# A change to a kernel

A Trainium2 kernel in raw Bass. Each change is traced through the code before it is run; then its result is given, and at the end why.

## The inputs

From the reference program:

~~~python
D_MODEL = 1024
BATCH = 1
SEQ = 512
DEPTH = 1
CHUNK = 64
N_META = 16
EPS = 1e-6
POOL_WIDTH = 512
POOL_GROUPS = 4
POOL_GROUP_DIM = POOL_WIDTH // POOL_GROUPS
POOL_WINDOWS = (2, 4, 8, 16)
GLA_HEADS = 4
GLA_DK = 64
GLA_DV = 128
GLA_KEY = GLA_HEADS * GLA_DK
GLA_VAL = GLA_HEADS * GLA_DV
GLA_GATE_RANK = 16
GLA_TAU = 16.0
D_FF = 4 * D_MODEL
IN_SIZES = (POOL_WIDTH, GLA_KEY, GLA_KEY, GLA_VAL, GLA_VAL, GLA_GATE_RANK, D_MODEL, D_MODEL)
N_IN = sum(IN_SIZES)
IN_SPLITS = [int(s) for s in np.cumsum(IN_SIZES)[:-1]]
MEM_LEN = 256
D_MIX = D_MODEL
D_RWKV = D_MIX // 2
D_CONV = D_MIX - D_RWKV
RWKV_HEAD = 64
RWKV_HEADS = D_RWKV // RWKV_HEAD
CONV_WIDTH = 31
DECAY_LORA = 64
AAA_LORA = 64
MV_LORA = 32
GATE_LORA = 128
XA_HEADS = 4
XA_HEAD_DIM = D_MODEL // XA_HEADS
D_FF_2 = -(-8 * D_MODEL // (3 * 256)) * 256
RMS_EPS = 1e-6
LN_EPS = 1e-5
GN_EPS = 64e-5
DECAY_SCALE = math.exp(-0.5)
N_RWKV_COLS = 3 * D_RWKV + DECAY_LORA + AAA_LORA + GATE_LORA
def setup_inputs(seed=0):
    out = dict(first_inputs(seed))
    for name, value in second_inputs(seed + 1).items():
        if name != "x":
            out[name + "_2"] = value
    return out
def setup_inputs(seed=0):
    import zlib
    import numpy as np
    out = dict(_drawn_inputs(seed))
    spreads = {}
    factors = {'b_gate': 3.307, 'gla_norm': 2.672, 'conv_ln_b_2': 4.667, 'k_k_2': 5.777, 'lnx_b_2': 5.768}
    for name, (base, spread) in spreads.items():
        noise = np.random.default_rng([zlib.crc32(name.encode()), seed]).standard_normal(out[name].shape)
        drawn = base * np.exp(spread * noise) if base else spread * noise
        out[name] = __import__('jax').numpy.asarray(drawn.astype(out[name].dtype))
    for name, factor in factors.items():
        out[name] = (out[name] * factor).astype(out[name].dtype)
    return out
~~~

## The kernel

This version passes the check below. Parts that the changes do not touch are left out, as marked.

~~~python
import concourse.bass as bass
from concourse import mybir
from contextlib import ExitStack
import math
P = 128
UNIT = 2048
DECAY = math.exp(-0.5)
CSH = 12
VECS = [("norm_mix", 8), ("pool_scale", 4), ("b_gate", 2), ("gla_norm", 4), ("norm_ffn", 8), ("norm_final", 8),
        ("mem_norm_g_2", 8), ("norm_gains_2", 48), ("mu_first_2", 14), ("conv_w_2", 124), ("conv_b_2", 4),
        ("conv_ln_g_2", 4), ("conv_ln_b_2", 4), ("w0_2", 4), ("a0_2", 4), ("k_k_2", 4), ("k_a_2", 4),
        ("r_k_2", 4), ("lnx_g_2", 4), ("lnx_b_2", 4)]
# ... lines 13 to 21 stand in the diff
        if n == name:
            return c
        c += k
    raise KeyError(name)
P_ORDER = [12, 13, 4, 0, 8, 5, 1, 9, 6, 2, 10, 7, 3, 11]
def unit_list():
    u = []
    def t(tag, w, r0, nk, cols, width=128, kind="T"):
        u.append((tag, w, r0, nk, tuple(cols), width, kind))
    def pair(tag, w, c0, n, nk=8, r0=0):
        for i in range(n):
            t(tag, w, r0, nk, (c0 + 256 * i, c0 + 256 * i + 128))
    pair("a", "w_in", 0, 2)
    pair("k", "w_in", 768, 1)
    t("lr", "w_in", 0, 8, (2048,), 16)
    pair("q", "w_in", 512, 1)
    for i in range(2):
        t("v", "w_in", 0, 8, (1024 + 256 * i,), 256, "M")
# ... lines 40 to 56 left out
    for i in range(4):
        t("vm", "wkv_2", 0, 8, (1024 + 256 * i,), 256, "M")
# ... lines 59 to 70 left out
        self.eng, self.used, self.sem, self.val = eng, False, None, 0
class Bank:
    def __init__(self, ap):
        self.ap, self.free = ap, []
def program(nc, wstream, vecs, cf, cu, xT, metaT, memT, pmix, gup, wau, gupg, out, x2s):
# ... lines 76 to 78 left out
    with ctx:
        def sb(name, shape, dt=f32):
            return ctx.enter_context(nc.sbuf_tensor(name, shape, dt))
        raw = [sb(f"raw{i}", [P, UNIT]) for i in range(2)]
        WH = [sb(f"wh{i}", [P, UNIT], f32r) for i in range(2)]
        WL = [sb(f"wl{i}", [P, UNIT], f32r) for i in range(2)]
        V = sb("vecs_sb", [P, NV + 8])
        C = sb("cf_sb", [P, NCF])
        U = sb("cu_sb", [P, NCU], u8)
        mh = sb("mh", [P, 8, 16])
        muh = sb("muh", [P, 8, 16], f32r)
        mul_ = sb("mul", [P, 8, 16], f32r)
        msq = sb("msq", [P, 2, 16])
        mrs = sb("mrs", [P, 16])
# ... lines 93 to 96 left out
        sm = sb("sm", [P, 64])
        tn = sb("tn", [P, 64])
        dsm2 = sb("dsm2", [P, 16])
        cuts = [0, 8, 24, 34, 47, 55, 71]
        class Zone:
            def __init__(self, tag, dt):
                self.parts = []
                for a, b_ in zip(cuts, cuts[1:]):
                    pad = nc.sbuf_tensor(f"pad_{tag}{a}", [P, 512 * a], f32) if a else None
                    if pad:
                        pad.__enter__()
                    g = nc.sbuf_tensor(f"{tag}{a}", [P, 512 * (b_ - a)], dt)
# ... lines 109 to 119 left out
        sb("zone", [P, 512 * cuts[-1]])
        banks = [Bank(ctx.enter_context(nc.psum_tensor(f"ps{i}", [P, 512], f32))) for i in range(8)]
        def F(s, n=512):
            return ZF[:, s * 512:s * 512 + n]
        def R(s, n=512):
            return ZR[:, s * 512:s * 512 + n]
        def vec(name, i=0):
            c = vcol(name) + i
            return V[:, c:c + 1]
        def mat(name):
            i = MATS.index(name)
            return C[:, i * 128:(i + 1) * 128]
        def eps(i):
            return C[:, len(MATS) * 128 + i:len(MATS) * 128 + i + 1]
        def mask(name):
            i = MASKS.index(name)
# ... lines 136 to 143 stand in the diff
        dsem, dcount = {}, {}
        def flat(x):
            for y in x:
                if y is None:
                    continue
                if isinstance(y, (list, tuple)):
                    yield from flat(y)
                else:
                    yield y
        def op(eng, fn, *after):
            after = list(flat(after))
            for t in after:
                t.used = True
            tok = Tok(eng)
            Q[eng].append((after, fn, tok))
            return tok
        def pe(fn, *a):
            return op("pe", fn, *a)
        def act(fn, *a):
            return op("act", fn, *a)
        def dve(fn, *a):
            return op("dve", fn, *a)
        def pool(fn, *a):
            return op("pool", fn, *a)
        def dma(sem, dst, src, *after):
# ... lines 169 to 172 left out
            tok = op("sp", lambda e: e.dma_start(dst, src), *after)
            tok.eng, tok.sem, tok.val = "dma", dsem[sem], dcount[sem]
            return tok
        def A(out_, in_, fn, *after, scale=1.0, bias=0.0):
            return act(lambda e: e.activation(out_, in_, fn, bias=bias, scale=scale), *after)
        def copyA(out_, in_, *after, scale=1.0):
            return act(lambda e: e.activation(out_, in_, ACT.Copy, scale=scale), *after)
        def TT(out_, a, b, o, *after, eng="dve"):
            return op(eng, lambda e: e.tensor_tensor(out_, a, b, o), *after)
        def TS(out_, a, s1, o1, *after, s2=None, o2=None, eng="dve"):
            if o2 is None:
                return op(eng, lambda e: e.tensor_scalar(out_, a, s1, None, o1), *after)
            return op(eng, lambda e: e.tensor_scalar(out_, a, s1, s2, o1, o2), *after)
        def STT(out_, a, s, b, o1, o2, *after, eng="dve"):
            return op(eng, lambda e: e.scalar_tensor_tensor(out=out_, in0=a, scalar=s, in1=b, op0=o1, op1=o2), *after)
        def RCP(out_, a, *after):
            return dve(lambda e: e.reciprocal(out_, a), *after)
        def MM(out_, l, r, *after, start=True, stop=True):
            return pe(lambda e: e.matmul(out_, l, r, start=start, stop=stop), *after)
        def TR(out_, in_, idn, *after):
            return pe(lambda e: e.transpose(out_, in_, idn), *after)
        def rb(ap):
            return ap.bitcast(f32)
        def split(hi, lo, src, *after, eng="dve"):
            a = copyA(hi, src, *after)
            return [a, TT(lo, src, rb(hi), ALU.subtract, a, eng=eng)]
        def split_scaled(hi, lo, src, s, *after):
            a = copyA(hi, src, *after, scale=s)
            return [a, STT(lo, src, s, rb(hi), ALU.mult, ALU.subtract, a)]
        DB, MB = banks[:3], banks[3:]
        EPSV = EPSCOLS
        def powr(o_, *after):
            w = o_.shape[1]
            e_ = C[0:o_.shape[0], len(MATS) * 128 + len(EPSCOLS):len(MATS) * 128 + len(EPSCOLS) + w]
            return TT(o_, o_, e_, ALU.pow, TCF, *after, eng="pool")
        def spread(dst, o_, t, nt, free, pool_=None, rows=128):
            pool_ = DB if pool_ is None else pool_
            b = acq(pool_)
            for i in range(nt):
                t2 = MM(b.ap[:, i * 128:i * 128 + rows], o_[:, i:i + 1].to_broadcast([rows, 128]),
                        mat("ident")[0:rows, 0:rows], t, b.free)
            x = copyA(dst, b.ap[:, 0:(nt - 1) * 128 + rows], t2, free)
            rel(pool_, b, x)
            return x
        def acq(pool_):
            return pool_.pop(0)
        def rel(pool_, b, *toks):
            b.free = list(flat(toks))
            pool_.append(b)
        units = unit_list()
        offs, o = [], 0
        for u in units:
            offs.append(o)
            o += unit_size(u) * P
        wd, ws, wdone = {}, {}, {}
        nxt = [0]
        def wdma(n):
# ... lines 230 to 232 left out
            src = wstream[offs[n]:offs[n] + P * sz].rearrange("(p n) -> p n", n=sz)
            wd[n] = dma(f"w{n % 2}", raw[n % 2][:, 0:sz], src, ws.get(n - 2))
        def wsplit(n):
# ... lines 236 to 240 left out
            for a, b in cuts:
                h, l, r_ = WH[n % 2][:, a:b], WL[n % 2][:, a:b], raw[n % 2][:, a:b]
                t = copyA(h, r_, wd[n], wdone.get(n - 2))
                toks.append([t, TT(l, r_, rb(h), ALU.subtract, t, wdone.get(n - 2))])
# ... lines 245 to 258 left out
        def step_bg(n=None):
            for g_ in list(bgs):
                for _ in range(pace.get(g_, rate[0]) if n is None else n):
# ... lines 262 to 266 left out
        def drain_bg(*gs):
            while any(g_ in bgs for g_ in gs) if gs else bgs:
                step_bg(1)
        def tile_T(unit, j, xs, N, evac, meta=None):
# ... lines 271 to 273 left out
            mb = acq(DB) if meta else None
# ... lines 275 to 285 left out
            if meta:
                for k in range(nk):
# ... lines 288 to 290 left out
                    def go(e, lh=lh, ll=ll, xh=xh, xl=xl, k=k):
                        e.matmul(mb.ap[0:w, 0:16], lh, xh, start=(k == 0), stop=False)
                        e.matmul(mb.ap[0:w, 0:16], lh, xl, start=False, stop=False)
                        return e.matmul(mb.ap[0:w, 0:16], ll, xh, start=False, stop=(k == nk - 1))
                    last = pe(go, xt, mb.free if k == 0 else None)
            wdone[n] = last
            if meta:
                t, tm = evac(b.ap[0:w, 0:N], mb.ap[0:w, 0:16], last)
                rel(DB, b, t)
                rel(DB, mb, tm)
# ... lines 301 to 304 left out
        def pair_ko(unit, xs, N, meta=None):
# ... lines 306 to 320 left out
            for j in range(2 if meta else 0):
                mb = acq(MB)
                mbs.append(mb)
                for k in range(nk):
# ... lines 325 to 327 left out
                    def go(e, lh=lh, ll=ll, xh=xh, xl=xl, k=k, mb=mb):
                        e.matmul(mb.ap[0:w, 0:16], lh, xh, start=(k == 0), stop=False)
                        e.matmul(mb.ap[0:w, 0:16], lh, xl, start=False, stop=False)
                        return e.matmul(mb.ap[0:w, 0:16], ll, xh, start=False, stop=(k == nk - 1))
                    last = pe(go, xt, mb.free if k == 0 else None)
# ... lines 333 to 396 left out
        TCF = dma("cf", C[:, :], cf)
# ... lines 398 to 440 left out
        def bg_pool():
            for gi in range(4):
                src, tk = a_ap(gi), ta[gi]
                cur, width = src, 1
                for s in range(gi + 1):
                    n0 = 2 * width - 1
                    dst = F(47, 528) if s % 2 == 0 else ZF[:, 47 * 512 + 528:47 * 512 + 1056]
                    tk = TT(dst[:, n0:528], cur[:, n0:528], cur[:, n0 - width:528 - width], ALU.add, tk,
# ... lines 449 to 507 left out
        def bg_gla():
            tb = []
            Dm = [F(55 + i) for i in range(2)]
            for i in range(2):
# ... lines 512 to 514 left out
                ts = []
# ... lines 516 to 538 left out
            for l in range(7):
                if l < 6:
                    m = 32 >> l
                    fk = []
                    for i in range(2):
# ... lines 544 to 550 left out
                        t2 = TT(F(51 + i), Dm[i], F(27 + i), ALU.mult, t, tq[i], prevm, tb, eng="pool")
# ... lines 552 to 560 left out
                for tp_ in range(2):
                    bb_ = [acq(MB), acq(MB)]
                    for par in range(2):
                        lo = 64 * par
                        for tl_ in range(2):
                            cs = slice((2 * tp_ + tl_) * 128, (2 * tp_ + tl_ + 1) * 128)
# ... lines 567 to 578 left out
            for i in range(2):
# ... lines 580 to 582 left out
                t2 = copyA(sm[:, 8 * i:8 * i + 8].unsqueeze(2), v3[:, :, 63:64], t)
                t2 = A(sm[:, 8 * i:8 * i + 8], sm[:, 8 * i:8 * i + 8], ACT.Exp, t2, scale=1.0 / 16)
# ... lines 585 to 624 left out
            for c in range(7):
                b = acq(MB)
                r0 = 64 * (c % 2)
# ... lines 628 to 641 left out
            for h in range(4):
                i, hh = h // 2, h % 2
                b = acq(MB)
                for tt in range(4):
                    cs = slice(tt * 128, (tt + 1) * 128)
# ... lines 647 to 693 left out
        for uu in range(4):
            un = wunit("ga")
            for j in range(2):
                i = 2 * uu + j
                def ev(p, t, i=i):
                    T = TMP if i % 2 == 0 else TMP2
                    x = TT(T, p, RSTD, ALU.mult, t, trs, tg[i % 2])
                    s = A(T, T, ACT.Sigmoid, x)
                    tya[i] = TT(F(43 + i), F(43 + i), T, ALU.mult, s, tya[i], eng="pool")
# ... lines 703 to 757 left out
        for g_ in range(4):
            hs = []
            def ev_f(i, hid_free=hid_free, hs=hs):
                def ev(p, t):
                    T, T2 = F(56 + i % 2), F(58 + i % 2)
                    x = STT(T, p, 0.0, RSTD, ALU.max, ALU.mult, t, trs, fst[i % 2], tgb)
                    y = A(T2, T, ACT.Square, x, fst[i % 2])
# ... lines 765 to 799 left out
        cB, t2 = stB.cols(28, add=False)
        x = TT(cB, cB, cA, ALU.mult, t1, t2)
# ... lines 802 to 806 left out
        x2v = x2s.rearrange("(k p) t -> p k t", p=P)
        tx, tsp = [], []
        ZC = [ZF[:, 47 * 512 + 542 * i:47 * 512 + 542 * (i + 1)] for i in range(4)]
# ... lines 810 to 812 left out
        def ev_cv(i, j):
            def ev(p, t):
# ... lines 815 to 817 left out
                T = F(56 + i % 2)
                x = TT(T, p, RSTD, ALU.mult, t, trs, cgf[i % 2])
                s = A(T, T, ACT.Sigmoid, x)
                thc[i] = TT(ZC[i][:, 30:542], ZC[i][:, 30:542], T, ALU.mult, s, tcu[i], tcz[i])
# ... lines 822 to 825 left out
        for i in range(8):
            tx.append(STT(F(i), F(i), vec("norm_final", i), RA, ALU.mult, ALU.mult, tra, th[i]))
# ... lines 828 to 833 left out
        def taps(i, t0, t1, dst, eng):
            while thc[i] is None:
# ... lines 836 to 838 left out
            for tap in range(t0, t1):
                w = V[:, vcol("conv_w_2") + tap * 4 + i:vcol("conv_w_2") + tap * 4 + i + 1]
                src = ZC[i][:, tap:tap + 512]
                if tap == 0:
                    t = TS(dst, src, w, ALU.mult, thc[i], tcz, hid_free, s2=vec("conv_b_2", i), o2=ALU.add, eng=eng)
                elif tap == t0:
                    t = TS(dst, src, w, ALU.mult, thc[i], tcz, hid_free, fst, eng=eng)
                elif eng == "dve":
                    t = STT(dst, src, w, dst, ALU.mult, ALU.add, t)
                else:
                    z = tap % 2
                    m = copyA(tmps[z], src, thc[i], tcz, tf[z], pt[z], scale=w)
# ... lines 851 to 857 left out
        def bg_conv():
# ... lines 859 to 861 left out
            while "cp" not in state:
# ... lines 863 to 865 left out
            for i in range(4):
                t = MM(b.ap[:, :], mat("ones512"), CO[i], tc[i], b.free, start=(i == 0), stop=(i == 3))
# ... lines 868 to 880 left out
            for i in range(4):
                x = STT(CO[i], CO[i], vec("conv_ln_g_2", i), F(61), ALU.mult, ALU.mult, s, mt[i])
                x = TS(CO[i], CO[i], vec("conv_ln_b_2", i), ALU.add, x)
                T = F(56 + i % 2)
                g_ = A(T, CO[i], ACT.Sigmoid, x, cgf[i % 2])
                x = TT(F(47 + i), CO[i], T, ALU.mult, g_, x, tc)
# ... lines 887 to 889 left out
            D["cvdone"] = cvres
            state["conv"] = True
        D = {}
# ... lines 893 to 899 left out
            last_cv = tile_T(un, 1, xs2, 512, ev_cv(i, 1))
        wau_sb, gupg_sb = F(40), F(41)
        tw1 = dma("wau", wau_sb, wau, hid_free)
        tw2 = dma("gupg", gupg_sb, gupg, hid_free)
        ZB = [ZF[:, 42 * 512 + 520 * i:42 * 512 + 520 * i + 513] for i in range(2)]
        zfree = [dve(lambda e, i=i: e.memset(ZB[i][:, 0:1], 0.0), hid_free) for i in range(2)]
        zc = [0]
        slot_of = {**{i: 24 + i for i in range(12)}, 12: 36, 13: 37}
        hv = V[:, NV:NV + 8]
        thv = [TS(hv[:, 0:4], V[:, vcol("w0_2"):vcol("w0_2") + 4], 0.5, ALU.mult, xs2[7][2]),
               TS(hv[:, 4:8], V[:, vcol("a0_2"):vcol("a0_2") + 4], 0.5, ALU.mult, xs2[7][2])]
        tp = {}
        RO = [24, 25, 26, 27]
        KS = [28, 29, 30, 31]
        VS = [32, 33, 34, 35]
        def v4(x):
# ... lines 916 to 925 stand in the diff
            pv = [trs, tx, tsp]
            for hp in range(4):
                while not all(f in tp for f in (12, 13, hp, 4 + hp, 8 + hp)):
                    yield
                r_, Kk, v_ = F(RO[hp]), F(KS[hp]), F(VS[hp])
                z_ = hp % 2
                nBt, Kt, Vt, Pt = F(3 + z_), F(5 + z_), F([7, 52][z_]), F([2, 59][z_])
                dsm = dsm2[:, 8 * z_:8 * z_ + 8]
                b = acq(MB)
                t = MM(b.ap[:, :], wau_sb[0:64, hp * 128:(hp + 1) * 128], F(36)[0:64, :], tp[12], tw1, b.free)
                x = A(sg, b.ap[:, :], ACT.Tanh, t, pv, thv, bias=hv[:, hp:hp + 1], scale=0.5)
                rel(MB, b, x)
                b = acq(MB)
                t = MM(b.ap[:, :], wau_sb[64:128, hp * 128:(hp + 1) * 128], F(36)[64:128, :], b.free)
                y = A(at, b.ap[:, :], ACT.Tanh, t, pv, thv, bias=hv[:, 4 + hp:5 + hp], scale=0.5)
                rel(MB, b, y)
                x = TS(sg, sg, 0.5, ALU.mult, x, s2=0.5, o2=ALU.add)
                y = TS(at, at, 0.5, ALU.mult, y, s2=0.5, o2=ALU.add)
                yield
                tb = dve(lambda e: e.tensor_tensor_scan(TC, RS512, sg, 0.0, ALU.mult, ALU.add), x, TCU, pv)
                b3 = c64(TC)
                mid = b3[:, :, 31:32]
                while hp >= 2 and ("fin", hp - 2) not in D:
                    yield
                fz = D.get(("fin", hp - 2))
                z = TT(dsm.unsqueeze(2), b3[:, :, 63:64], mid, ALU.subtract, tb, fz)
                z = TT(dsm[:, 0:7].unsqueeze(2), dsm[:, 0:7].unsqueeze(2), b3[:, 1:8, 31:32], ALU.add, z)
                tD = A(dsm, dsm, ACT.Exp, z, scale=-DECAY)
                tdd = TT(c64(TD), b3, mid.to_broadcast([P, 8, 64]), ALU.subtract, tb, pv)
                yield
                q1 = TS(kkv, Kk, vec("k_k_2", hp), ALU.mult, tp[4 + hp], pv)
                q2 = A(TC, kkv, ACT.Square, q1, z, tdd)
                b = acq(MB)
                hs2 = c64(mat("blk"))[:, :, 0:1]
                for tt in range(4):
                    t = MM(b.ap[:, 2 * tt:2 * tt + 2], TC[:, tt * 128:(tt + 1) * 128], hs2, q2, b.free)
# ... lines 962 to 967 left out
                for tt in range(4):
                    for hh in range(2):
                        t = MM(b.ap[64 * hh:64 * hh + 64, tt * 128:(tt + 1) * 128],
                               nc_[:, 2 * tt + hh:2 * tt + hh + 1].to_broadcast([P, 64]), mat("ident"), q3, b.free)
                tkk = TT(kkv, kkv, b.ap[:, :], ALU.mult, t, q1)
                rel(MB, b, tkk)
                q4 = TS(TC, at, 1.0, ALU.subtract, y, t, s2=vec("k_a_2", hp), o2=ALU.mult)
                tkp = STT(kp, TC, 1.0, Kk, ALU.add, ALU.mult, q4, pv)
                yield
                q5 = STT(TC, r_, vec("r_k_2", hp), kp, ALU.mult, ALU.mult, tkp, tp[hp])
                b = acq(MB)
                t = MM(b.ap[:, :], mat("blk"), TC, q5, b.free)
                bon, tbon = b, t
                b = acq(MB)
                for tt in range(4):
                    cs = slice(tt * 128, (tt + 1) * 128)
                    t = TR(b.ap[:, cs], v_[:, cs], mat("ident"), tp[8 + hp], b.free)
                while z_ and "conv" not in state:
                    yield
                tVt = copyA(Vt, b.ap[:, :], t, fz, pv, D.get("cvdone") if z_ else None)
                rel(MB, b, tVt)
# ... lines 989 to 997 stand in the diff
                e3 = TT(nB, kkv, at, ALU.mult, tkk, y, pf)
                tnB = STT(nB, nB, -1.0, Kk, ALU.mult, ALU.mult, e3, e2)
                tKk = TT(Kk, kp, Kk, ALU.mult, tkp, tnB, e2)
                yield
                e4 = TT(TD, TD, sg, ALU.subtract, e1, e2, tdd)
                e4 = A(TD, TD, ACT.Exp, e4, scale=-DECAY)
                tP = TT(Pp, kkv, TD, ALU.mult, e4, tro, tkk)
                ttr = []
                for src, dst, tk in ((nB, nBt, tnB), (Kk, Kt, tKk), (Pp, Pt, tP)):
                    b = acq(MB)
                    for tt in range(4):
                        cs = slice(tt * 128, (tt + 1) * 128)
                        t = TR(b.ap[:, cs], src[:, cs], mat("ident"), tk, b.free)
                    x = copyA(dst, b.ap[:, :], t, fz, pf)
                    rel(MB, b, x)
                    ttr.append(x)
                    yield
                pv = [tP, tnB, tKk, tro, tBV, q5, tkp, e4, tD]
                D[("prep", hp)] = {"in": [tro, tP, tnB, tKk, tVt] + ttr, "nBt": nBt, "Pt": Pt, "Kt": Kt, "Vt": Vt, "ro": r_,
# ... lines 1017 to 1037 stand in the diff
                    b = acq(MB)
                    for tt in range(4):
# ... lines 1040 to 1119 stand in the diff
            Y1, M2, ND, SS = F(8), F(9), F(42), F(43)
            prev = None
            for hp in range(4):
                while ("head", hp, 0) not in D or ("head", hp, 1) not in D:
                    yield
                d = D[("prep", hp)]
                res = [D[("head", hp, 0)], D[("head", hp, 1)]]
                nBt, Kt, Vt, ro, dsm, tD = d["nBt"], d["Kt"], d["Vt"], d["ro"], d["dsm"], d["tD"]
                fz = [D["pdone"], prev]
                b = acq(MB)
                for hh in range(2):
                    r0 = 64 * hh
                    for tt in range(4):
                        cs = slice(tt * 128, (tt + 1) * 128)
                        t = MM(b.ap[r0:r0 + 64, cs], res[hh]["GH"][:, tt * 128:tt * 128 + 64], res[hh]["QT"][:, cs],
                               res[hh]["tGH"], res[hh]["tQT"], b.free)
                tY1 = TT(Y1, b.ap[:, :], ro, ALU.add, t, d["in"], fz)
# ... lines 1137 to 1140 left out
                for par in range(2):
                    c0 = 64 * par
                    n2 = 4 - par
                    for hh in range(2):
                        r0 = 64 * hh
                        for a_ in range(n2):
                            t = MM(bb_[par].ap[r0:r0 + 64, a_ * 64:(a_ + 1) * 64],
                                   res[hh]["GH"][c0:c0 + 64, a_ * 128:a_ * 128 + 64],
                                   nBt[c0:c0 + 64, a_ * 128 + r0:a_ * 128 + r0 + 64], bb_[par].free, d["in"])
                    one = []
                    for hh in range(2):
                        r0 = 64 * hh
                        idn = mat("ident")[r0:r0 + 64, r0:r0 + 64].unsqueeze(1).to_broadcast([64, n2, 64])
                        mv = M2[r0:r0 + 64, :].rearrange("p (a two b) -> p two a b", two=2, b=64)[:, par, 0:n2, :]
                        one.append(TT(mv, c64(bb_[par].ap[r0:r0 + 64, 0:64 * n2]), idn, ALU.add, t, fz))
                    rel(MB, bb_[par], one)
                    tl += one
# ... lines 1158 to 1160 left out
                for par in range(2):
                    c0 = 64 * par
                    n2 = 4 - par
                    for hh in range(2):
                        r0 = 64 * hh
                        for a_ in range(n2):
                            kc = slice(a_ * 128 + r0, a_ * 128 + r0 + 64)
                            o_ = bb_[par].ap[r0:r0 + 64, a_ * 64:(a_ + 1) * 64]
                            MM(o_, Kt[c0:c0 + 64, kc], Vt[c0:c0 + 64, kc], bb_[par].free, stop=False)
                            t = MM(o_, nBt[c0:c0 + 64, kc], res[hh]["GH"][c0:c0 + 64, a_ * 128 + 64:a_ * 128 + 128],
                                   start=False)
                    nv = ND.rearrange("p (a two b) -> p two a b", two=2, b=64)[:, par, 0:n2, :]
                    dv = dsm.rearrange("p (a two) -> p two a", two=2)[:, par, 0:n2].unsqueeze(2).to_broadcast([P, n2, 64])
                    x = TT(nv, c64(bb_[par].ap[:, 0:64 * n2]), dv, ALU.mult, t, tD, fz)
                    rel(MB, bb_[par], x)
                    tN.append(x)
                yield
                tS = dve(lambda e: e.memset(SS[:, 0:64], 0.0), fz)
                tS = [tS, dve(lambda e: e.tensor_copy(SS[:, 64:128], ND[:, 0:64]), tN, fz)]
                for c in range(1, 7):
                    b = acq(MB)
                    for hh in range(2):
                        r0 = 64 * hh
                        t = MM(b.ap[r0:r0 + 64, 0:64], M2[r0:r0 + 64, c * 64:(c + 1) * 64],
                               SS[r0:r0 + 64, c * 64:(c + 1) * 64], b.free, tS, tl)
                    tS = STT(SS[:, (c + 1) * 64:(c + 2) * 64], b.ap[:, 0:64], dsm[:, c:c + 1],
# ... lines 1187 to 1190 left out
                for hh in range(2):
                    r0 = 64 * hh
                    for tt in range(4):
                        cs = slice(tt * 128, (tt + 1) * 128)
                        o_ = b.ap[r0:r0 + 64, cs]
                        MM(o_, Vt[:, tt * 128 + r0:tt * 128 + r0 + 64], res[hh]["RT"][:, cs], b.free, res[hh]["tRT"],
                           stop=False)
                        MM(o_, res[hh]["GH"][:, tt * 128 + 64:tt * 128 + 128], res[hh]["QT"][:, cs], start=False, stop=False)
                        for c in (2 * tt, 2 * tt + 1):
                            t = MM(b.ap[r0:r0 + 64, c * 64:(c + 1) * 64], SS[r0:r0 + 64, c * 64:(c + 1) * 64],
                                   Y1[r0:r0 + 64, c * 64:(c + 1) * 64], tS, tY1, start=False, stop=(c % 2 == 1))
                yy, T1 = M2, ND
                ty = copyA(yy, b.ap[:, :], t)
                rel(MB, b, ty)
                D[("fin", hp)] = [t, tS]
                yield
                b = acq(MB)
                t = MM(b.ap[:, :], mat("blk64"), yy, ty, b.free)
# ... lines 1209 to 1213 left out
                hs2 = c64(mat("blk64"))[:, :, 0:1]
                for tt in range(4):
                    t = MM(b.ap[:, 2 * tt:2 * tt + 2], T1[:, tt * 128:(tt + 1) * 128], hs2, t2_, b.free)
# ... lines 1217 to 1220 left out
                t4_ = TS(yy, yy, vec("lnx_g_2", hp), ALU.mult, t1_, t2_)
                yield
                b = acq(MB)
                for tt in range(4):
                    for hh in range(2):
                        t = MM(b.ap[64 * hh:64 * hh + 64, tt * 128:(tt + 1) * 128],
                               gc[:, 2 * tt + hh:2 * tt + hh + 1].to_broadcast([P, 64]), mat("ident"), x, b.free)
# ... lines 1228 to 1230 left out
                t = MM(b.ap[:, :], gupg_sb[:, hp * 128:(hp + 1) * 128], F(37), tp[13], tw2, b.free)
                t4_ = STT(yy, yy, vec("lnx_b_2", hp), d["BV"], ALU.add, ALU.add, t4_, d["tBV"])
                t4_ = TT(yy, yy, b.ap[:, :], ALU.mult, t4_, t)
                rel(MB, b, t4_)
                s = split(R(RO[hp]), R(KS[hp]), yy, t4_, tY1, d["in"])
                yr[hp] = (R(RO[hp]), R(KS[hp]), s)
# ... lines 1237 to 1240 left out
        for uu in range(7):
            un = wunit("p")
            for j in range(2):
                f = P_ORDER[oi]
                oi += 1
                def ev(p, t, f=f):
# ... lines 1247 to 1252 left out
                    w = STT(F(slot_of[f]), dd, vec("mu_first_2", f), z[:, 1:513], ALU.mult, ALU.add, y, x, hid_free)
# ... lines 1254 to 1261 left out
        D["pdone"] = [last_p, zfree]
        rate[0] = 3
        while DB:
# ... lines 1265 to 1268 left out
        hd = [D[("head", 2, 0)]["tGH"], D[("head", 2, 1)]["tGH"], D[("prep", 3)]["in"]]
        ch = [R(16), R(17), R(60), R(38)]
        cat = [(ch[i], R(47 + i), split(ch[i], R(47 + i), F(47 + i), cvres[i], hd)) for i in range(4)] + yr
        allrw = [p_[2] for p_ in yr] + [D[("fin", 3)]]
        txr = [dma(f"x{i}", F(i), x2v[:, i, :], tsp, allrw) for i in range(8)]
        tx = list(txr)
        def residual(ys, yt, gi, tx, t, nxt_slots, nxt_g, wfree, stat_next):
            outp = []
            for i in range(8):
                a = STT(ys[i], ys[i], vec("norm_gains_2", 8 * gi + i), RSTD, ALU.mult, ALU.mult, t, yt[i])
# ... lines 1279 to 1288 left out
        for uu in range(4):
            un = wunit("wo2")
            for j in range(2):
                i = 2 * uu + j
                def ev(p, t, i=i):
                    x = copyA(YS[i], p, t, allrw)
# ... lines 1295 to 1298 left out
        tmr = dma("mem", mraw.rearrange("p (k t) -> p k t", t=256), memT.rearrange("(k p) t -> p k t", p=P), allrw)
# ... lines 1300 to 1302 left out
        for k in range(8):
            src = mraw[:, k * 256:(k + 1) * 256]
            ks = slice((k % 2) * 256, (k % 2) * 256 + 256)
            hi, lo = R(32 + k // 2)[:, ks], R(mlo[k // 2])[:, ks]
            s = split_scaled(hi, lo, src, vec("mem_norm_g_2", k), tmr, allrw)
            mst.add(src, tmr)
# ... lines 1309 to 1345 left out
        def bg_att():
            prf = [None, None]
            ptfree = [None, None]
            def scores(h):
                z = h % 2
                tpr = []
                for tt in range(4):
                    b = acq(MB)
                    for d in range(2):
                        t = MM(b.ap[:, 0:256], QS[2 * h + d][:, tt * 128:(tt + 1) * 128], km_ap[2 * h + d],
# ... lines 1356 to 1370 left out
            for h in range(5):
                if h < 4:
                    while tqq[2 * h] is None or tqq[2 * h + 1] is None:
# ... lines 1374 to 1382 left out
                for mt in range(2):
                    b = acq(MB)
                    for tt in range(4):
                        src = F(24 + 2 * z + tt // 2)[:, (tt % 2) * 256 + mt * 128:(tt % 2) * 256 + mt * 128 + 128]
                        t = TR(b.ap[:, tt * 128:(tt + 1) * 128], src, mat("ident"), tpr, b.free)
                    x = copyA(PT[mt], b.ap[:, :], t, ptfree[z], last_o2)
# ... lines 1389 to 1392 left out
                for d in range(2):
                    b = acq(MB)
                    for mt in range(2):
                        t = MM(b.ap[:, :], vm_ap[mt][g_][:, d * 128:(d + 1) * 128], PT[mt], tt_, tvm, b.free,
# ... lines 1397 to 1407 left out
        def ev_q(i):
            def ev(p, t):
                tqq[i] = STT(QS[i], p, 1.0 / 16, RSTD, ALU.mult, ALU.mult, t, trs3, tx)
# ... lines 1411 to 1424 left out
        for uu in range(4):
            un = wunit("xo")
            for j in range(2):
                i = 2 * uu + j
                def ev(p, t, i=i):
                    x = copyA(YS[i], p, t, last_att)
# ... lines 1431 to 1442 left out
        for g_ in range(3):
            nt = 8 if g_ < 2 else 6
            hs = []
            def ev_g(i, j, dn_free=dn_free, hs=hs):
                T, T2 = F(56 + i % 2), F(58 + i % 2)
                def ev0(p, t):
                    x = TT(T, p, RSTD, ALU.mult, t, trs4, fst[i % 2], tx)
                    y = A(T2, T, ACT.Sigmoid, x, fst[i % 2])
                    y = TT(T, T, T2, ALU.mult, x, y, eng="pool")
                    fst[i % 2] = y
                    return x
                def ev1(p, t):
                    x = TT(T2, p, RSTD, ALU.mult, t, fst[i % 2])
                    y = TT(T, T, T2, ALU.mult, x, fst[i % 2], eng="pool")
                    s = split(R(32 + i), R(40 + i), T, y, dn_free, eng="pool")
# ... lines 1458 to 1470 left out
            for uu in range(4):
                un = wunit("dn")
                for j in range(2):
                    i = 2 * uu + j
                    def ev(p, t, i=i, g_=g_):
                        if g_ == 0:
                            x = copyA(AC[i], p, t, last_xo, tx)
# ... lines 1478 to 1486 left out
        ov = out.rearrange("(k p) t -> p k t", p=P)
        outs = []
        for i in range(8):
            a = STT(AC[i], AC[i], vec("norm_gains_2", 40 + i), RSTD, ALU.mult, ALU.mult, t, tac[i])
# ... lines 1491 to 1493 left out
        for n in names[:4]:
            c = 0
            for after, fn, tok in Q[n]:
# ... lines 1497 to 1499 left out
        def run(eng, n):
            seen = {}
            for after, fn, tok in Q[n]:
                need = {}
                for t in after:
# ... lines 1505 to 1507 left out
                    if t.val > need.get(k, (0, None))[0]:
                        need[k] = (t.val, t.sem)
                for k, (v, s) in need.items():
                    if v > seen.get(k, 0):
                        eng.wait_ge(s, v)
                        seen[k] = v
                if fn is None:
                    continue
                ins = fn(eng)
                if tok.eng == "dma":
                    ins.then_inc(tok.sem, 16)
                elif tok.used:
# ... lines 1520 to 1536 left out
def lay_out(inputs):
    import numpy as np
    I = {k: np.asarray(v) for k, v in inputs.items()}
    flat = []
    for tag, w, r0, nk, cols, width, kind in unit_list():
        W = I[w].reshape(I[w].shape[-2], I[w].shape[-1])[r0:r0 + nk * 128]
        if kind == "T":
            x = np.stack([W[:, c:c + width].reshape(nk, 128, width) for c in cols], 0)
            x = x.transpose(2, 0, 1, 3)
        else:
            x = W[:, cols[0]:cols[0] + width].reshape(nk, 128, width).transpose(1, 0, 2)
        flat.append(np.ascontiguousarray(x).reshape(-1))
    vs = []
    for n, k in VECS:
        vs.append(I[n].reshape(k, 128).T)
    C = np.zeros((128, NCF), np.float32)
    blk = np.kron(np.eye(2), np.ones((64, 64)))
    mats = {"ones1024": np.full((128, 128), 1 / 1024), "ones512": np.full((128, 128), 1 / 512),
            "ones128": np.full((128, 128), 1 / 128), "blk": blk, "blk64": blk / 64, "ident": np.eye(128)}
    for i, m in enumerate(MATS):
        C[:, i * 128:(i + 1) * 128] = mats[m]
# ... lines 1558 to 1565 stand in the diff
    for i in range(6):
        m = 32 >> i
# ... lines 1568 to 1579 stand in the diff
    Cu[:, o:o + 528] = r
    r = np.ones(512, np.float32)
    r[0::64] = 0
    Cu[:, o + 528:] = r
    return {
        "wstream": np.concatenate(flat), "vecs": np.ascontiguousarray(np.concatenate(vs, 1)), "cf": C, "cu": Cu,
        "xT": np.ascontiguousarray(I["x"][0].T), "metaT": np.ascontiguousarray(I["meta_tokens"].T),
        "memT": np.ascontiguousarray(I["mem_2"][0].T),
        "pmix": np.ascontiguousarray(I["w_pool_mix"][0].transpose(1, 0, 2).reshape(128, 512)),
        "gup": np.ascontiguousarray(I["w_gate_up"][0]),
        "wau": np.ascontiguousarray(np.concatenate([I["w_up_2"][0], I["a_up_2"][0]], 0)),
        "gupg": np.ascontiguousarray(I["g_up_2"][0]),
    }
def kernel(**inputs):
    import numpy as _np
    import concourse.bacc as _bacc
# ... lines 1596 to 1606 left out
    return _np.ascontiguousarray(r.results[0]["out_0"].T).reshape(1, 512, 1024)
~~~

## The check

Each version is built for the chip and then run in the instruction-level simulator with its race detector on. The run must end, and the outputs must be finite and agree with the reference within bounds. A version can fail by a data race, a semaphore race, a deadlock, NaN or inf, wrong values, a read of memory that it has not written, or a refusal by the build. The simulator fills memory that was never written with NaN and refuses most reads of bytes that still belong to an earlier tile.

## Change 1, to the kernel above

~~~diff
--- before.py
+++ after.py
@@ -13,9 +13,12 @@
 NV = sum(n for _, n in VECS)
 EPSCOLS = [1e-6, 1e-5, 64e-5, 0.0]
 MATS = ["ones1024", "ones512", "ones128", "blk", "blk64", "ident"]
-NCF = len(MATS) * 128 + len(EPSCOLS) + 16 + 6
-MASKS = [f"g{i}" for i in range(7)] + ["le", "lt"] + [f"u{i}" for i in range(6)] + [f"l{i}" for i in range(6)]
-NCU = len(MASKS) * 128 + 2 * 128 + 528 + 512
+NCF = len(MATS) * 128 + len(EPSCOLS) + 16
+MASKS = [f"g{i}" for i in range(7)] + ["le", "lt"]
+CMASKS = ["lt", "g6"] + [f"u{i}" for i in range(6)]
+CM0 = len(MASKS) * 128
+RS0 = CM0 + len(CMASKS) * 64
+NCU = RS0 + 528 + 512
 def vcol(name):
     c = 0
     for n, k in VECS:
@@ -136,8 +139,11 @@
             return U[:, i * 128:(i + 1) * 128]
         def mask4(name):
             return mask(name).unsqueeze(1).to_broadcast([P, 4, 128])
-        RS528 = U[:, len(MASKS) * 128 + 256:len(MASKS) * 128 + 256 + 528]
-        RS512 = U[:, len(MASKS) * 128 + 256 + 528:NCU]
+        def cmask(name):
+            i = CMASKS.index(name)
+            return U[:, CM0 + i * 64:CM0 + (i + 1) * 64].unsqueeze(1).to_broadcast([P, 4, 64])
+        RS528 = U[:, RS0:RS0 + 528]
+        RS512 = U[:, RS0 + 528:NCU]
         names = ["pe", "act", "dve", "pool", "sp"]
         Q = {n: [] for n in names}
         esem = {n: ctx.enter_context(nc.semaphore(f"s_{n}")) for n in names[:4]}
@@ -916,10 +922,6 @@
             return x.rearrange("p (a b) -> p a b", b=128)
         def c64(x):
             return x.rearrange("p (a b) -> p a b", b=64)
-        def bits(x, l, v):
-            return x.rearrange("p (a two b) -> p a two b", two=2, b=1 << l)[:, :, v, :]
-        def part(x, l):
-            return x.rearrange("p (a b) -> p a b", b=1 << l)
         def bg_prep():
             sg, at, TC, TD, kkv, kp = F(38), F(39), F(65), F(66), F(67), F(69)
             Pp, nB = F(0), F(1)
@@ -989,9 +991,9 @@
                 tBV = TT(v_, bon.ap[:, :], v_, ALU.mult, tbon, t, tp[8 + hp])
                 rel(MB, bon, tBV)
                 yield
-                while hp >= 1 and not (("prod", hp - 1, 0) in D and ("prod", hp - 1, 1) in D):
+                while hp >= 1 and not (("prodq", hp - 1, 0) in D and ("prodq", hp - 1, 1) in D):
                     yield
-                pf = [D.get(("prod", hp - 1, 0)), D.get(("prod", hp - 1, 1))] if hp else [pv]
+                pf = [D.get((f, hp - 1, hh)) for f in ("prod", "prodq") for hh in range(2)] if hp else [pv]
                 e1 = A(Pp, TD, ACT.Exp, tdd, pf, scale=-DECAY)
                 tro = TT(r_, r_, Pp, ALU.mult, e1, tp[hp], q5)
                 e2 = A(Kk, TD, ACT.Exp, tdd, tkp, q1, scale=DECAY)
@@ -1017,21 +1019,32 @@
                                    "K": Kk, "dsm": dsm, "tD": tD, "BV": v_, "tBV": tBV}
         def bg_head(z_, hh):
             r0 = 64 * hh
-            X1, AA, Z, T = [F(i) for i in [(10, 11, 12, 13), (14, 15, 16, 17), (18, 19, 20, 21), (22, 23, 68, 70)][2 * z_ + hh]]
-            AT = X1
-            PX = F([51, 58][z_])[:, 256 * hh:256 * hh + 256]
+            s0, s1, s2 = [F(10 + 3 * (2 * z_ + hh) + i) for i in range(3)]
+            AT, AA, Z, T, PK, PX = s0[:, 0:256], s0[:, 256:512], s1[:, 0:256], s1[:, 256:512], s2[:, 0:256], s2[:, 256:512]
+            X1 = AT
             Pp, nB = F(0), F(1)
             RT = F([53, 54, 62, 63][2 * z_ + hh])
             QT = F([55, 56, 64, 46][2 * z_ + hh])
-            PK = F([57, 61, 45, 44][2 * z_ + hh])
+            GH = F([57, 61, 45, 44][2 * z_ + hh])
             last = [None]
+            def chunks(fn):
+                for tt in range(4):
+                    for par in range(2):
+                        t = fn(slice(64 * par, 64 * par + 64), slice(64 * tt, 64 * tt + 64), tt, par)
+                return t
+            def turn(src, tk):
+                b = acq(MB)
+                return b, chunks(lambda ps, cs, tt, par: MM(b.ap[ps, cs], src[ps, cs], mat("ident")[ps, ps], tk, b.free))
+            def mul(l, r, *tk, b=None, c0=0):
+                b = b or acq(MB)
+                return b, chunks(lambda ps, cs, tt, par: MM(b.ap[ps, c0 + 64 * tt:c0 + 64 * tt + 64], l[ps, cs], r[ps, cs],
+                                                            tk, b.free))
             for hp in (z_, z_ + 2):
                 while ("prep", hp) not in D or (hp >= 2 and ("fin", hp - 2) not in D) or "pdone" not in D:
                     yield
                 while "conv" not in state:
                     yield
                 d = D[("prep", hp)]
-                GH = PK
                 ro, Kk, Vt, Pt, din = d["ro"], d["K"], d["Vt"], d["Pt"], d["in"]
                 fz = [D.get(("fin", hp - 2)), last, D["pdone"], cvres]
                 def prod(lhs, rhs):
@@ -1040,80 +1053,71 @@
                         cs = slice(tt * 128, (tt + 1) * 128)
                         t = MM(b.ap[:, cs], lhs[r0:r0 + 64, cs], rhs[r0:r0 + 64, cs], b.free, din)
                     return b, t
-                b, t = prod(nB, Pp)
-                tAT = TT(v4(AT), v4(b.ap[:, :]), mask4("lt"), ALU.mult, t, fz)
+                def cprod(lhs, rhs):
+                    b = acq(MB)
+                    def one(ps, cs, tt, par):
+                        ts = slice(128 * tt + 64 * par, 128 * tt + 64 * par + 64)
+                        return MM(b.ap[ps, cs], lhs[r0:r0 + 64, ts], rhs[r0:r0 + 64, ts], b.free, din)
+                    return b, chunks(one)
+                b, t = cprod(nB, Pp)
+                tAT = TT(c64(AT), c64(b.ap[:, 0:256]), cmask("lt"), ALU.mult, t, fz)
                 rel(MB, b, tAT)
-                idb = mat("ident").unsqueeze(1).to_broadcast([P, 4, 128])
-                tZ = TT(v4(Z), v4(AT), mask4("u0"), ALU.mult, tAT, fz)
-                tZ = TT(v4(Z), v4(Z), idb, ALU.add, tZ, TCF, eng="pool")
-                yield
-                b, t = prod(Kk, Pp)
-                tPK = TT(v4(PK), v4(b.ap[:, :]), mask4("lt"), ALU.mult, t, fz)
-                rel(MB, b, tPK)
-                b = acq(MB)
-                for tt in range(4):
-                    cs = slice(tt * 128, (tt + 1) * 128)
-                    t = TR(b.ap[:, cs], AT[:, cs], mat("ident"), tAT, b.free)
-                tAA = copyA(AA, b.ap[:, :], t, fz)
+                tZ = TT(c64(Z), c64(AT), cmask("u0"), ALU.mult, tAT, fz)
+                tZ = TT(c64(Z), c64(Z), cmask("g6"), ALU.add, tZ)
+                yield
+                b, t = turn(AT, tAT)
+                tAA = copyA(AA, b.ap[:, 0:256], t, fz)
                 tATf = t
                 rel(MB, b, tAA)
                 yield
-                b, t = prod(Kk, ro)
-                tRT = TT(v4(RT), v4(b.ap[:, :]), mask4("le"), ALU.mult, t, fz)
-                rel(MB, b, tRT)
-                b = acq(MB)
-                for tt in range(4):
-                    cs = slice(tt * 128, (tt + 1) * 128)
-                    t = TR(b.ap[:, cs], Z[:, cs], mat("ident"), tZ, b.free)
-                tT = copyA(T, b.ap[:, :], t, fz)
+                b, t = turn(Z, tZ)
+                tT = copyA(T, b.ap[:, 0:256], t, fz)
                 rel(MB, b, tT)
-                yield
-                b, t = prod(nB, ro)
-                tQT = TT(v4(QT), v4(b.ap[:, :]), mask4("le"), ALU.mult, t, fz)
-                rel(MB, b, tQT)
+                b, t = cprod(Kk, Pp)
+                tPK = TT(c64(PK), c64(b.ap[:, 0:256]), cmask("lt"), ALU.mult, t, fz)
+                rel(MB, b, tPK)
                 D[("prod", hp, hh)] = [t]
                 yield
-                b = acq(MB)
-                for tt in range(4):
-                    t = MM(b.ap[:, tt * 64:(tt + 1) * 64], PK[:, tt * 128:(tt + 1) * 128],
-                           Vt[:, tt * 128 + r0:tt * 128 + r0 + 64], tPK, b.free, din)
-                tX = copyA(PX, b.ap[:, 0:256], t, fz)
-                rel(MB, b, tX)
+                def side(n):
+                    if n == 1:
+                        b, t = prod(Kk, ro)
+                        out_ = TT(v4(RT), v4(b.ap[:, :]), mask4("le"), ALU.mult, t, fz)
+                    elif n == 2:
+                        b, t = prod(nB, ro)
+                        D[("prodq", hp, hh)] = [t]
+                        out_ = TT(v4(QT), v4(b.ap[:, :]), mask4("le"), ALU.mult, t, fz)
+                    else:
+                        b = acq(MB)
+                        t = chunks(lambda ps, cs, tt, par: MM(b.ap[ps, cs], PK[ps, cs],
+                                                              Vt[ps, tt * 128 + r0:tt * 128 + r0 + 64], tPK, b.free, din))
+                        out_ = copyA(PX, b.ap[:, 0:256], t, fz)
+                    rel(MB, b, out_)
+                    return out_
+                sd = {}
                 tx0 = [tATf, tZ]
                 for l in range(1, 6):
-                    b = acq(MB)
-                    for tt in range(4):
-                        cs = slice(tt * 128, (tt + 1) * 128)
-                        t = MM(b.ap[:, tt * 64:(tt + 1) * 64], AA[:, cs], bits(Z[:, cs], l, 1), tAA, tZ, tT, b.free)
-                    mb, n2 = 1 << l, 64 >> l
-                    x1v = X1.rearrange("p (t a two b) -> p t a two b", t=4, two=2, b=mb)[:, :, :, 1, :]
-                    mk = bits(mask(f"u{l}"), l, 1).unsqueeze(1).to_broadcast([P, 4, n2, mb])
-                    tX1 = TT(x1v, b.ap[:, 0:256].rearrange("p (t a b) -> p t a b", t=4, b=mb), mk, ALU.mult, t, tx0)
+                    b, t = mul(AA, Z, tAA, tZ, tT)
+                    tX1 = TT(c64(X1), c64(b.ap[:, 0:256]), cmask(f"u{l}"), ALU.mult, t, tx0)
                     rel(MB, b, tX1)
+                    if l < 4:
+                        sd[l] = side(l)
                     yield
-                    b = acq(MB)
-                    for tt in range(4):
-                        cs = slice(tt * 128, (tt + 1) * 128)
-                        t = MM(b.ap[:, tt * 64:(tt + 1) * 64], T[:, cs], bits(X1[:, cs], l, 1), tX1, tT, b.free)
+                    b, t = mul(T, X1, tX1, tT)
                     if l < 5:
-                        for tt in range(4):
-                            cs = slice(tt * 128, (tt + 1) * 128)
-                            t = MM(b.ap[:, 256 + tt * 64:256 + (tt + 1) * 64], X1[:, cs], bits(T[:, cs], l, 0))
-                    tZ = TT(bits(Z, l, 1), bits(Z, l, 1), part(b.ap[:, 0:256], l), ALU.add, t, tZ)
+                        b, t2 = mul(X1, T, tX1, tT, b=b, c0=256)
+                    tZ = TT(Z, Z, b.ap[:, 0:256], ALU.add, t, tZ)
                     if l < 5:
-                        tT = STT(bits(T, l, 0), part(b.ap[:, 256:512], l), C[:, NCF - 6 + l:NCF - 5 + l], bits(T, l, 0),
-                                 ALU.mult, ALU.add, t, tT)
+                        tT = TT(T, T, b.ap[:, 256:512], ALU.add, t2, tT)
                     rel(MB, b, tZ, tT)
                     yield
                 b = acq(MB)
-                for tt in range(4):
-                    cs = slice(tt * 128, (tt + 1) * 128)
-                    t = MM(b.ap[:, tt * 128:tt * 128 + 64], Z[:, cs], Pt[:, tt * 128 + r0:tt * 128 + r0 + 64], tZ, b.free)
-                    t = MM(b.ap[:, tt * 128 + 64:tt * 128 + 128], Z[:, cs], PX[:, tt * 64:(tt + 1) * 64], tX)
-                tGH = copyA(GH, b.ap[:, :], t)
+                chunks(lambda ps, cs, tt, par: MM(b.ap[ps, tt * 128:tt * 128 + 64], Z[ps, cs],
+                                                  Pt[ps, tt * 128 + r0:tt * 128 + r0 + 64], tZ, b.free))
+                t = chunks(lambda ps, cs, tt, par: MM(b.ap[ps, tt * 128 + 64:tt * 128 + 128], Z[ps, cs], PX[ps, cs], sd[3]))
+                tGH = copyA(GH, b.ap[:, :], t, fz)
                 rel(MB, b, tGH)
                 last = [t, tGH]
-                D[("head", hp, hh)] = dict(GH=GH, tGH=tGH, QT=QT, tQT=tQT, RT=RT, tRT=tRT)
+                D[("head", hp, hh)] = dict(GH=GH, tGH=tGH, QT=QT, tQT=sd[2], RT=RT, tRT=sd[1])
                 yield
         yr = [None] * 4
         def bg_fin():
@@ -1558,8 +1562,6 @@
     for i, e in enumerate(EPSCOLS):
         C[:, len(MATS) * 128 + i] = e
     C[:, len(MATS) * 128 + len(EPSCOLS):] = -0.5
-    for i in range(6):
-        C[:, NCF - 6 + i] = np.arange(128) >> i & 1
     s, t = np.meshgrid(np.arange(128), np.arange(128), indexing="ij")
     same = s // 64 == t // 64
     M = {"le": same & (s <= t), "lt": same & (s < t)}
@@ -1568,12 +1570,13 @@
         M[f"g{i}"] = (s // (2 * m) == t // (2 * m)) & (s // m != t // m)
         m = 1 << i
         M[f"u{i}"] = (s // (2 * m) == t // (2 * m)) & (s // m < t // m)
-        M[f"l{i}"] = M[f"u{i}"].T
     M["g6"] = s == t
     Cu = np.zeros((128, NCU), np.float32)
     for i, m in enumerate(MASKS):
         Cu[:, i * 128:(i + 1) * 128] = M[m]
-    o = len(MASKS) * 128 + 256
+    for i, m in enumerate(CMASKS):
+        Cu[:, CM0 + i * 64:CM0 + (i + 1) * 64] = np.tile(M[m][:64, :64], (2, 1))
+    o = RS0
     r = np.ones(528, np.float32)
     r[0] = 0
     r[16::64] = 0
~~~

### Trace

1. The diff, hunk by hunk.
 - Constants: `NCF` loses 6 columns; `MASKS` keeps 9 names; `CMASKS` (8 masks, 64 wide) sits at `CM0`; `RS0` moves the scan masks; `NCU` is resized.
 - `cmask(name)` gives a `[P,4,64]` broadcast view; `RS528` and `RS512` start from `RS0`.
 - `bits` and `part` go.
 - `bg_prep` waits on `prodq` as well as `prod`.
 - `bg_head` buffers: three slots each from `F(10 + 3*(2*z_+hh))`, split in halves; `GH` takes the old `PK` slots; helpers `chunks`, `turn` and `mul` arrive.
 - `bg_head` body: compact 64x64 blocks, `cprod`, `side(n)`, a full-width doubling loop, new `GH` matmuls.
 - `lay_out`: bit columns and `l*` masks go; `CMASKS` are filled.

2. Constants. `CM0` = 9·128 = 1152, `RS0` = 1152 + 8·64 = 1664, `NCU` = 1664 + 528 + 512 = 2704. The host writes 528 values from `o = RS0` and the rest from `o + 528`, which agrees with `RS528` and `RS512`. Columns after `EPSCOLS` are now 16 of -0.5, the region `powr` reads. `M["u0"]` to `M["u5"]`, `M["lt"]` and `M["g6"]` all exist before the `CMASKS` loop. The tile `np.tile(M[m][:64,:64],(2,1))` fills both partition halves. These hold together.

3. Slots. Heads (z,hh) = (0,0), (0,1), (1,0), (1,1) take 10–12, 13–15, 16–18, 19–21. All lie inside the zone cut 8..24 and inside slots that the old heads used. `Y1` and `M2` at 8 and 9 do not meet them. First writes of AT, Z, AA, T, PK and PX all pass `fz`, which holds `D["pdone"]`.

4. Does `ch = [R(16), R(17), ...]` still wait for the right head? Slots 16 and 17 now belong to heads 1 and 3 with hh=0, while `hd` names head 2. The writer is `copyA` on the scalar queue, built after all of `yr` exists. That same queue earlier holds head 3's `tGH = copyA(GH, b.ap[:, :], t, fz)`, which waits for the last matmul, and matmuls complete in program order (the Trainium skill, TensorE page). That matmul follows every read of AT, AA, Z and T, and the matmuls waited on their writers. The queue is strict FIFO, so the overwrite is ordered.

5. `prod`/`prodq`. `prod` is set after `cprod(Kk, Pp)`, the last `Pp` read. `nB` is last read in `side(2)`, whose PE token goes to `prodq`. `pf` carries all four tokens, and e1 (`Pp`) and e3 (`nB`) pass `pf`. Can the added build wait deadlock? Head hp-1 needs only prep hp-1 and needs nothing from prep hp to reach `side(2)` at l=2, so it ends.

6. Arithmetic. `mul(AA, Z)` gives AAᵀZ = AT·Z; masking by u_l leaves the off-diagonal block at level l. `mul(T, X1)` gives Z·X1, and `mul(X1, T)` gives (Z·X1)ᵀ, the update for T = Zᵀ. Levels 1 to 5 on 64-wide blocks, after u0, complete the inverse of I − AT. `side(3)` gives PKᵀ·Vt per chunk, and GH keeps the old column layout tt·128 and tt·128+64. The values would be right.

7. PE tiles. `chunks` alternates par 0 and 1: row tile 0 writes partitions 0–63 and row tile 64 writes 64–127 of one bank. Is that a row-tile collision? The skill's PSUM page gives the measured collision per bank × 32-partition quadrant; the two pars never share a quadrant, and bg_fin already issues this diagonal form (`M2[r0:r0+64]` into `b.ap[r0:r0+64, 0:64]`). In `cprod` the row tile is the single `r0`. No shared quadrant arises.

8. Loop reuse, l=1 then l=2. X1 is rewritten after `t` of `mul(AA, Z)`, a matmul later on PE than both reads of X1, so that overwrite is safe. `Z` is rewritten after `t` of `mul(T, X1)`, later than the read of Z by `mul(AA, Z)`. `T` is rewritten after `t2`. The SBUF operands are ordered.

9. PSUM in the second half of the loop, l=1. One bank `b` is acquired by `b, t = mul(T, X1, tX1, tT)`: eight matmuls into columns 0–255, `t` being the eighth. Then `b, t2 = mul(X1, T, tX1, tT, b=b, c0=256)` puts eight more into columns 256–511 of the same 2 KiB bank, on all 128 partitions. The evacuation is `tZ = TT(Z, Z, b.ap[:, 0:256], ALU.add, t, tZ)`: its waits are `t` and the old `tZ`, not `t2`. In the removed code the second loop assigned to `t` itself, so the Z add waited for all sixteen matmuls.

10. Does something else order them? The second `mul` waits for `tX1`, `tT` and `b.free`; none comes from the new `tZ`. The vector queue before this `tZ` holds the X1 multiply and, at l=1 or 2, the side multiply (`RT`, `QT`); their PE tokens precede `mul(T, X1)` on PE, and other generators' work is not tied to `t2`. The only wait on `t2` is in `tT`, queued behind `tZ`. So once the eighth matmul signals, the vector engine may read the bank while matmuls nine to sixteen write it.

11. Disjoint columns do not rescue it. The PSUM page of the Trainium skill says two engines in the same bank × quadrant collide whatever the address, TensorE-write with VectorE-read included, and the colliding reader can get wrong data; its rule is to guard by bank × quadrant. Here all four quadrants of one bank are shared. Levels 1 to 4 repeat it for every hp and hh; l=5 has no second `mul` and is clean.

12. Remaining places. At l=5 `tT` is unchanged and harmless in `rel`. The GH bank is read after the last chunk token, which covers both groups. `turn`, `cprod` and `side` each read after their own last matmul. `sd[1]`, `sd[2]` and `sd[3]` are set at l=1 to 3, before their use. The vector-engine masks are u8 operands of the kind used before.

13. Weighing. Addresses, masks, algebra and SBUF ordering hold. The one fault is the Z add, waiting for `t` while the second `mul` still writes the same bank. Nothing printed orders the pair, and the matmuls are issued directly after one another, so the overlap is likely on the first head. The forecast is a PSUM bank conflict reported as a data race; the main doubt is whether the detector judges by bank or only by bytes, since the bytes are disjoint.

Verdict before the run: it fails with a data race (chance of passing: 27 in 100).

### Result

The version failed with a data race.

~~~text
PsumBankConflict: PSUM bank conflict (core 0): DVE READ(ps7) and the earlier PE WRITE(ps7) both use PSUM bank 7, partitions 0-31, and nothing orders them: the earlier instruction is PE instruction #3993 and engine DVE is only synchronized with PE instructions through #3986.
Prior Instruction I-4905 :  PE Matmult out=[dt.float32@ps7_set+448:[[512, 64], [1, 64]]] in=[dt.float32@zf8_set+1984:[[8192, 64], [1, 64]], dt.float32@zf8_set+1216:[[8192, 64], [1, 64]]] start_tensor_calc=True stop_tensor_calc=True tile_size=(64, 64) tile_position=(0, 0) 
Current Instruction I-12839 : DVE TensorTensor wait:S[s_pe]>=247 out=[dt.float32@zf8_set+1536:[[8192, 128], [1, 256]]] in=[dt.float32@zf8_set+1536:[[8192, 128], [1, 256]], dt.float32@ps7_set:[[512, 128], [1, 256]]] op=AluOpType.add  update:S[s_dve]++1
~~~

## Trying a fix

Steps 9 to 11 found this. The prior write at `ps7_set+448` is the `tt=3`, `par=0` matmul of the second `mul`, PE #3993; the DVE add into `Z` at `zf8_set+1536` is synchronized only through #3986, the first `mul`'s last matmul.

~~~diff
--- before.py
+++ after.py
@@ -1105,8 +1105,8 @@
                     b, t = mul(T, X1, tX1, tT)
                     if l < 5:
-                        b, t2 = mul(X1, T, tX1, tT, b=b, c0=256)
+                        b, t = mul(X1, T, tX1, tT, b=b, c0=256)
                     tZ = TT(Z, Z, b.ap[:, 0:256], ALU.add, t, tZ)
                     if l < 5:
-                        tT = TT(T, T, b.ap[:, 256:512], ALU.add, t2, tT)
+                        tT = TT(T, T, b.ap[:, 256:512], ALU.add, t, tT)
                     rel(MB, b, tZ, tT)
                     yield
~~~

With `t` rebound to the second `mul`'s last token, both adds wait for all sixteen matmuls; at `l=5` it stays the eighth. Neither `mul` waits for the new `tZ` or `tT`, so no cycle arises, and no slot or bank is added. The remaining risk is a fault hidden behind this stop, such as the slots 16 and 17 that `ch` reuses or wrong values, but the trace's algebra and queue order recount cleanly. Chance of passing: 83 in 100.

The patched version passed the check.

The pass confirms that making the Z add wait for the second group's last token removes the conflict and uncovers no other fault; it was not run on a chip. The patch cures the fault. It gives up the overlap of that add with the second group, an overlap that one shared bank does not allow. Adding `t2` to the waits of `tZ` would have served as well.

## Why change 1 failed

The deciding rule is in the Trainium skill's PSUM page: guard by bank × quadrant, not by address, so disjoint columns give no protection. The kernel before the change shared a bank between the two groups too, but its second loop reassigned `t`, so the Z add waited for both.

On a chip an overlap raises `PSUM_COLLISION` and can return wrong data to the reader; the chip itself was not run.

The trace in hindsight. The forecast was right, and by the real cause. Step 9 decided it, by asking which token the Z add waits for; step 10 showed that nothing the Z add waits for, and nothing ahead of it on the vector queue, covers `t2`.

Step 9 is false in "the Z add waited for all sixteen matmuls": the removed code ran two loops over `range(4)`, eight matmuls in all; sixteen is the new count.

Step 5 is false in "needs only prep hp-1": `bg_head` also yields until `"pdone"`, `"conv"` and, from hp 2 on, the `fin` of two heads earlier are present.

Step 13's doubt, bank or bytes, is settled: the check judges by bank and refused disjoint columns. The patched version's pass bears out its view that the Z add was the one fault for this check.

To carry over. When two matmul groups write one PSUM bank, check that every read or write of that bank by another engine, in a 32-partition quadrant that a group writes, is ordered against that group's matmuls, by its own wait or through other waits, since disjoint columns do not separate them.
